# A change to a kernel

A Trainium2 kernel in raw Bass. Each change is traced through the code before it is run; then its result is given, and at the end why.

## The inputs

From the reference program:

~~~python
D_MODEL = 1024
BATCH = 1
SEQ = 256
DEPTH = 2
N_MIXERS = 2
N_SB_LAYERS = (DEPTH + 1) // 2
N_MLA_LAYERS = DEPTH // 2
Q_BLOCK = 128
EPS = 1e-6
SB_HEADS = 16
SB_HEAD_DIM = D_MODEL // SB_HEADS
MLA_HEADS = 16
MLA_Q_LORA = 256
MLA_KV_LORA = 128
MLA_NOPE_DIM = 64
MLA_ROPE_DIM = 32
MLA_V_DIM = 64
ROPE_THETA = 10000.0
D_FF = 2816
FFN_RESIDUAL_WEIGHT = 0.5
N_NORMS_PER_LAYER = 6
N_A_LAYERS = DEPTH // 2
N_B_LAYERS = DEPTH - N_A_LAYERS
M_HEADS = 4
M_DV = D_MODEL // M_HEADS
M_DK = M_DV // 2
M_CHUNK = 64
GATE_CAP = 15.0
M_QK_W = M_HEADS * M_DK
M_V_W = M_HEADS * M_DV
M_IN_COLS = 2 * M_QK_W + 2 * M_V_W + 2 * M_HEADS
M_SPLITS = [M_QK_W, 2 * M_QK_W, 2 * M_QK_W + M_V_W, 2 * M_QK_W + 2 * M_V_W, 2 * M_QK_W + 2 * M_V_W + M_HEADS]
A_HEAD_DIM = 64
A_Q_HEADS = D_MODEL // A_HEAD_DIM
A_KV_HEADS = 4
A_GROUP = A_Q_HEADS // A_KV_HEADS
WINDOW = 128
ROPE_DIM = A_HEAD_DIM // 4
ROPE_THETA_2 = 500000.0
D_FF_2 = 4 * D_MODEL
PLE_DIM = 256
LN_EPS = 1e-5
def setup_inputs(seed=0):
    out = dict(first_inputs(seed))
    for name, value in second_inputs(seed + 1).items():
        if name != "x":
            out[name + "_2"] = value
    return out
def setup_inputs(seed=0):
    import zlib
    import numpy as np
    out = dict(_drawn_inputs(seed))
    spreads = {}
    factors = {'a_b_igate_2': 64.0,
     'a_head_norm_g_2': 36.907,
     'kv_b_2': 8.0,
     'b_b_q_2': 50.167,
     'b_sinks_2': 8.0,
     'b_b_o_2': 4.262,
     'ple_b_gate_2': 8.0}
    for name, (base, spread) in spreads.items():
        noise = np.random.default_rng([zlib.crc32(name.encode()), seed]).standard_normal(out[name].shape)
        drawn = base * np.exp(spread * noise) if base else spread * noise
        out[name] = __import__('jax').numpy.asarray(drawn.astype(out[name].dtype))
    for name, factor in factors.items():
        out[name] = (out[name] * factor).astype(out[name].dtype)
    return out
~~~

## The kernel

This version passes the check below. Parts that the changes do not touch are left out, as marked.

~~~python
from contextlib import ExitStack
import numpy as np
import concourse.bass as bass
from concourse import mybir
F32 = mybir.dt.float32
F32R = mybir.dt.float32r
I32 = mybir.dt.int32
ALU = mybir.AluOpType
ACT = mybir.ActivationFunctionType
AX = mybir.AxisListType
P = 128
S = 256
T = S // P
D = 1024
KD = D // P
BANK = 512
RAW = 2
RING = 4
UNIT = 2048
# ... lines 20 to 26 left out
HEADS = 16
HD = 64
PAIRS = HEADS // 2
QB = 3 * P
# ... lines 31 to 36 left out
M_HEADS = 4
M_DK = 128
M_DV = 256
# ... lines 40 to 49 left out
class Chain:
# ... lines 51 to 56 left out
    def count(self, ins):
        self.n += 1
        ins.then_inc(self.sem, 1)
def inverse_frequencies(theta, width):
    return (np.float32(theta) ** (-(np.arange(0, width, 2, dtype=np.float32) / np.float32(width)))).astype(np.float32)
def build(nc, a, out):
    ctx = ExitStack()
    with ctx:
# ... lines 65 to 69 left out
        xn = sb("scratch_rows", [P, T, D])
        xT = sb("turned_halves", [P, 2, KD, S], F32R)
        xTh, xTl = xT[:, 0], xT[:, 1]
        raw = sb("weights_raw", [P, RAW, UNIT])
        whi = sb("weights_high", [P, RING, UNIT], F32R)
        wlo = sb("weights_low", [P, RING, UNIT], F32R)
# ... lines 76 to 85 left out
        with nc.sbuf_tensor("work_front", [P, 9216], F32), nc.sbuf_tensor("softplus_halves", [P, 2, 4, QB], F32R) as halves, \
                nc.sbuf_tensor("exact_masks", [P, 4, P], F32R) as sb_masks:
            sb_high, sb_low = halves[:, 0], halves[:, 1]
        work = sb("work", [P, 13312])
        probs_T = sb("probs_turned", [P, 2, QB])
        neg_tri = sb("minus_lower", [P, P])
        neg_ones = sb("minus_ones", [P, P])
# ... lines 93 to 103 left out
        att_stat = sb("attention_stat", [P, 5, 2 * HEADS])
# ... lines 105 to 107 left out
        acc = ctx.enter_context(nc.psum_tensor("acc", [P, T, D], F32))
        wk = ctx.enter_context(nc.psum_tensor("wk", [P, 4, BANK], F32))
# ... lines 110 to 115 left out
        unit_done = sem("unit_done")
# ... lines 117 to 126 left out
        var_ready = sem("variance_ready")
        dev_ready = sem("deviation_ready")
# ... lines 129 to 186 left out
        plan, at = [], 0
# ... lines 188 to 210 left out
        def slot(tensor, u, k):
            return ring(tensor, u).rearrange("p (k n) -> p k n", k=k)
        NARROW = {}
        for name, U, _ in plan:
# ... lines 215 to 237 left out
        def column_half(c):
            return slice(c * BANK, (c + 1) * BANK)
# ... lines 240 to 247 left out
        sb_q = work[:, 0:2048].rearrange("p (j s) -> p j s", s=S)
        sb_k = work[:, 2048:4096].rearrange("p (j s) -> p j s", s=S)
        sb_v = work[:, 4096:6144].rearrange("p (t d) -> p t d", t=T)
        sb_a = work[:, 6144:6144 + 4 * QB].rearrange("p (b n) -> p b n", b=4)
        sb_e = work[:, 7680:7680 + 4 * QB].rearrange("p (b n) -> p b n", b=4)
        mla_q = work[:, 0:3072].rearrange("p (t h w) -> p t h w", t=T, h=HEADS)
        mla_qT = work[0:MLA_W, 3072:7168].rearrange("p (h s) -> p h s", s=S)
        mla_kT = work[0:MLA_W, 7168:11264].rearrange("p (h s) -> p h s", s=S)
        mla_v = work[:, 11264:13312].rearrange("p (t d) -> p t d", t=T)
        swa_q = work[:, 0:2048].rearrange("p (t h w) -> p t h w", t=T, h=HEADS)
        swa_kv = work[:, 2048:3072].rearrange("p (t n) -> p t n", t=T)
        swa_qT = work[:, 3072:5120].rearrange("p (j s) -> p j s", s=S)
        swa_kT = work[:, 7168:7680].rearrange("p (a s) -> p a s", s=S)
        swa_pairs = swa_q.rearrange("p t (j e) w -> p t j (e w)", e=2)
        hid_flat = hid.rearrange("p b n -> p (b n)")
        def head(name, n):
            return 8 * (n // 8) + 4 * (n % 2) + n % 8 // 2 if name == "swa" else n
        def raised(name, h):
# ... lines 266 to 279 stand in the diff
        ml_inv, ml_var, ml_half, ml_rs, ml_scale = [
            ml_small[:, c:c + 8] for c in (112, 120, 128, 136, 144)]
# ... lines 282 to 294 stand in the diff
        cos2 = trig[:, 80:96].rearrange("p (t n) -> p t n", t=T)
        NMAX, SUMS, RECIP, SINKX, SMALL = range(5)
        ATT = ("rows_kept_v", "roped", "fill_ready", "fill_a", "fill_v", "v_kept", "scores_ready",
               "max_ready", "probs_ready", "probs_turned", "probs_kept", "out_ready", "sum_read")
        mla_s = {n: sem("mla_" + n) for n in ATT + ("in_ready", "q_rows", "v_first", "k_copied", "squares", "c_scaled", "c_read",
                                                    "c_rows", "cq_turned", "k_kept", "ckv_turned", "cq_high", "ckv_high", "cq_kept",
                                                    "ckv_kept")}
        swa_s = {n: sem("swa_" + n) for n in ATT + ("scores_read", "roped_v", "sink_exp")}
        p_loaded = sem("ple_rows_loaded")
        ple_s = {n: sem("ple_" + n) for n in ("turned", "high", "kept", "biased", "gate", "projected", "half_projected", "times")}
        half_ready = sem("last_half_ready")
        whole = work[:, 12288:12800]
        ple_rows = work[:, 12800:13312].rearrange("p (t n) -> p t n", t=T)
        def sb_out(j, r=slice(0, S)):
            if j < 6:
                return hTh[:, j // 2, j % 2, r], hTl[:, j // 2, j % 2, r]
            return xTh[:, j, r], xTl[:, j, r]
        def sb_rows(n):
            return wk[:, n, :] if n < 2 else acc[:, n % 2, BANK:D]
        def rope(E, order, rows, sin, cos, n, at, tiles=range(T)):
# ... lines 315 to 317 left out
            prods = [work[:, at + j * size:at + (j + 1) * size]
                     .rearrange("p (t h n) -> p t h n", t=T, h=heads) for j in range(4)]
            x1, x2 = rows[:, :, :, 0:n], rows[:, :, :, n:2 * n]
            for t in tiles:
                c = cos[:, t, :].unsqueeze(1).broadcast_to([P, heads, n])
                s_ = sin[:, t, :].unsqueeze(1).broadcast_to([P, heads, n])
                for dst, src, by in ((0, x1, c), (1, x2, s_), (2, x2, c), (3, x1, s_)):
                    last = E.tensor_tensor(prods[dst][:, t], src[:, t], by, ALU.mult)
                    if not (t == tiles[-1] and dst == 3):
                        order.count(last)
            order.link(last)
            for t in tiles:
                last = E.tensor_tensor(x1[:, t], prods[0][:, t], prods[1][:, t], ALU.subtract)
                order.count(last)
                last = E.tensor_tensor(x2[:, t], prods[2][:, t], prods[3][:, t], ALU.add)
# ... lines 333 to 341 left out
        def _(sp):
            opened = []
            def load(u, src, k, n):
# ... lines 345 to 350 left out
                if raw_at[u] == RAW:
                    for name, at, _ in plan:
                        if name in ("sb", "mla", "mlstm") and (raw_before[u] or 0) < at < u:
                            sp.wait_ge(*((sbs["out_ready"], HEADS) if name == "sb" else (mixed, MIXED_AT[name] + 2 * T)))
                sp.dma_start(slot(raw, u, k)[:, :, 0:n], src).then_inc(landed[raw_at[u]], 16)
# ... lines 356 to 438 left out
            sp.dma_start(out_d[:, 1, BANK:D], x[:, 1, BANK:D]).then_inc(out_stored, 16)
            sp.wait_ge(out_stored, 48)
        @block.gpsimd
        def _(pool):
# ... lines 443 to 452 left out
            nc.gpsimd.memset(neg_ones[:, :], -1.0).then_inc(pool_chain, 1)
# ... lines 454 to 459 left out
            for col, theta, width in ((0, 10000.0, ROPE), (16, 500000.0, ROPE2)):
                for j, f in enumerate(inverse_frequencies(theta, width)):
                    ins = nc.gpsimd.memset(inv_freq[:, col + j:col + j + 1], float(f))
                    ins.then_inc(freq_ready, 1)
# ... lines 464 to 473 left out
            for j, b in enumerate(("a_b_igate_2", "a_b_fgate_2")):
                pool.dma_start(gate_bias[j * M_HEADS:(j + 1) * M_HEADS, 0:1],
                               a[b][0].rearrange("(h o) -> h o", o=1)).then_inc(ml["bias_loaded"], 16)
            pool.dma_start(sinks[:, :], a["b_sinks_2"][0].partition_broadcast(P)).then_inc(sinks_loaded, 16)
            def mla_stage():
                pool.wait_ge(trig_ready, 1)
                pool.wait_ge(mla_s["ckv_kept"], 4)
                pool.dma_start(mla_kT[NOPE:MLA_W, 1:HEADS, :],
                               mla_kT[NOPE:MLA_W, 0:1, :].broadcast_to([ROPE, HEADS - 1, S])).then_inc(mla_s["k_copied"], 16)
            def mlstm_stage(s, nv):
                if s:
# ... lines 485 to 490 stand in the diff
                sel = ml_select.rearrange("p (h n) -> p h n", n=P)
                nc.gpsimd.affine_select(out=sel, in_=sel, compare_op=ALU.not_equal, fill=-1.0, base=0,
                                        pattern=[[-1, M_HEADS], [0, P]], channel_multiplier=1).then_inc(ml["consts"], 1)
                pool.wait_ge(vec_loaded[nv % 3], 16 * (nv // 3 + 1))
                for t in range(T):
                    pool.wait_ge(ml["o_kept"], t + 1)
                    nc.gpsimd.tensor_tensor(ml_gate[:, t, :], ml_gate[:, t, :], vec[:, nv % 3, :],
                                            ALU.mult).then_inc(ml["gated"], 1)
            def swa_stage():
# ... lines 500 to 531 left out
        def _(pe):
            def wait_unit(u):
                pe.wait_ge(unit_ready, u + 1)
            def product(dst, left, right, first, last):
                (lh, ll), (rh, rl) = left, right
                nc.tensor.matmul(dst, lh, rh, start=first, stop=False)
                nc.tensor.matmul(dst, lh, rl, start=False, stop=False)
                return nc.tensor.matmul(dst, ll, rh, start=False, stop=last)
            fresh, mix_fresh = [None] * T, [None]
            def turn_half(name, c):
                for t in range(T):
                    pe.wait_ge(mixed, MIXED_AT[name] + T * c + t + 1)
                    for k in range(4 * c, 4 * c + 4):
                        at = (k % 2) * S + t * P
# ... lines 546 to 571 left out
            def pair_rows(dst, b, t, weights, k0):
                r = slice(t * P, (t + 1) * P)
                wait_turned(b, t, turned_high)
                for k in (2 * b, 2 * b + 1):
                    wh, wl = weights(k - k0)
# ... lines 577 to 584 left out
            def half_up(u, h, bank):
                wh, wl = slot(whi, u, 8), slot(wlo, u, 8)
# ... lines 587 to 591 left out
            def group_up(u, bank):
                wait_unit(u)
                half_up(u, 0, bank)
                half_up(u, 1, bank).then_inc(unit_done, 1)
            def joined_half(u, h, bank):
                wh, wl = slot(whi, u, 8), slot(wlo, u, 8)
# ... lines 598 to 610 left out
            def high_rows(dst, t, weights, pairs, k0):
                r = slice(t * P, (t + 1) * P)
                for b in pairs:
                    wait_turned(b, t, turned_high)
                    for k in (2 * b, 2 * b + 1):
                        wh, wl = weights(k - k0)
# ... lines 617 to 626 left out
            def group_piece(u, j, apart):
                wh, wl = slot(whi, u + j, 8), slot(wlo, u + j, 8)
                return (lambda t: acc[:, t, j * apart:j * apart + GW]), (lambda k: (wh[:, k, :], wl[:, k, :])), range(KD // 2), 0
            def tile_piece(u, j, dst, n):
                wh, wl = slot(whi, u + j, 4), slot(wlo, u + j, 4)
# ... lines 632 to 661 left out
            def open_joint(u, turn_second):
                both = slice(u % RING, u % RING + 2)
                wh = whi[:, both, :].rearrange("p u (k n) -> p k u n", k=8)
                wl = wlo[:, both, :].rearrange("p u (k n) -> p k u n", k=8)
# ... lines 666 to 681 left out
            def down_tile(u, b, t, first, last):
                wh, wl = slot(whi, u, 2), slot(wlo, u, 2)
# ... lines 684 to 709 left out
            def row_tile(u, dst, k0, t, n):
                wh, wl = slot(whi, u, 4), slot(wlo, u, 4)
                for b in (k0 // 2, k0 // 2 + 1):
                    mm = pair_rows(dst, b, t, lambda k: (wh[:, k, 0:n], wl[:, k, 0:n]), k0)
# ... lines 714 to 728 left out
                                mm.then_inc(result, 1)
                    else:
                        for h in range(2):
                            wait_unit(u + h)
                            for t in range(T):
                                mm = row_tile(u + h, dst(t, c), 4 * h, t, n)
                            mm.then_inc(unit_done, 1)
            def out_product(U, name, o):
                mix_fresh[0] = o
# ... lines 738 to 744 stand in the diff
                            mm.then_inc(unit_done, 1)
                        if (c, t) == ((1, 0) if name == "mlstm" else (0, 1)):
                            turn_half(name, 1)
                for t in range(T):
                    for c in range(2):
                        if t == 0:
                            wait_unit(U + 2 + c)
                        mm = row_tile(U + 2 + c, acc[:, t, c * BANK:(c + 1) * BANK], 4, t, BANK)
                        if t == T - 1:
# ... lines 754 to 758 left out
            def ffn(U, H, turn_second, between):
# ... lines 760 to 771 left out
                for r in range(2, FG):
# ... lines 773 to 779 left out
                    else:
                        group_up(up, 2)
# ... lines 782 to 812 left out
            def sb_stage(U, turn_second):
                row_product(U, lambda t, c: acc[:, t, c * BANK:(c + 1) * BANK], turn_second=turn_second)
                def group(n, half):
                    if half == 0:
                        wait_unit(U + 4 + n)
                        if n >= 4:
                            pe.wait_ge(sbs["k_kept" if n % 2 else "q_kept"], n // 2)
                    wh, wl = slot(whi, U + 4 + n, 8), slot(wlo, U + 4 + n, 8)
# ... lines 821 to 826 left out
                def out_tile(u, c, k0, t):
                    wait_unit(u)
                    wh, wl = slot(whi, u, 4), slot(wlo, u, 4)
# ... lines 830 to 833 left out
                def scores(p):
                    pe.wait_ge(sbs["q_kept"], p // 2 + 1)
                    pe.wait_ge(sbs["k_kept"], p // 2 + 1)
                    if p >= 2:
                        pe.wait_ge(sbs["weights_ready"], 2 * p - 2)
# ... lines 839 to 858 left out
                def values(p):
                    pe.wait_ge(sbs["weights_ready"], 2 * p + 2)
# ... lines 861 to 866 left out
                    for o, w, at in heads:
                        nc.tensor.matmul(o[:, P:S], sb_v[:, 1, at:at + HD], w[:, S:QB], start=False, stop=True,
                                         skip_group_check=True).then_inc(sbs["out_ready"], 1)
# ... lines 870 to 874 left out
                pe.wait_ge(sbs["v_kept"], 1)
# ... lines 876 to 936 left out
                    nc.tensor.matmul(acc[:, 1, c], p[:, S:QB], v(h, 1), start=False, stop=True).then_inc(sm["out_ready"], 1)
# ... lines 938 to 958 left out
            def mla_stage(U, turn_second):
# ... lines 960 to 974 left out
                def q_tile(u, t, dsts):
                    wait_unit(u)
                    wh, wl = slot(whi, u, 2), slot(wlo, u, 2)
# ... lines 978 to 1023 left out
                wh, wl = whi[:, u % RING, :], wlo[:, u % RING, :]
                for j in range(PAIRS):
# ... lines 1026 to 1028 left out
                    if f >= 6:
                        pe.wait_ge(mla_s["k_kept"], f - 5)
# ... lines 1031 to 1035 left out
                def v_tile(t):
                    wh, wl = slot(whi, u, HEADS), slot(wlo, u, HEADS)
# ... lines 1038 to 1045 left out
                def q_bank_free(f):
                    if f < 14:
                        pe.wait_ge(mla_s["k_kept"], f - 5)
# ... lines 1049 to 1054 left out
                def scores(h):
# ... lines 1056 to 1065 left out
                    nc.tensor.matmul(s[:, P:QB], q[:, P:S], k, start=True, stop=True).then_inc(mla_s["scores_ready"], 1)
# ... lines 1067 to 1079 left out
            def mlstm_stage(U, turn_second, o):
# ... lines 1081 to 1083 left out
                wh, wl = slot(whi, u, 8), slot(wlo, u, 8)
                for k in range(KD):
                    mm = product(wk[0:8, 0, 0:S], (wh[:, k, 0:8], wl[:, k, 0:8]), (xTh[:, k, :], xTl[:, k, :]), k == 0, k == KD - 1)
                mm.then_inc(unit_done, 1)
                group_up(U + 5, 1)
                group_up(U + 6, 2)
                pe.wait_ge(ml["gates_ready"], 1)
                for j, rows in enumerate((ML_PRE, ML_FORGET)):
                    mm = nc.tensor.matmul(wk[0:M_HEADS, 3, j * S:(j + 1) * S], ident[0:8, j * M_HEADS:(j + 1) * M_HEADS], rows,
# ... lines 1093 to 1099 stand in the diff
                for j, rows in enumerate((ML_G, ML_FLOOR)):
                    for t in range(T):
# ... lines 1102 to 1114 stand in the diff
                    nc.tensor.matmul(z[:, S:QB], k[:, P:S], q[:, P:S], start=True, stop=True).then_inc(ml["scores_ready"], 1)
# ... lines 1116 to 1133 stand in the diff
                for h in range(M_HEADS):
                    scores(h)
                v_unit(1)
                v_unit(2)
                pe.wait_ge(ml["v_kept"], 1)
                outputs(0)
                outputs(1)
                v_unit(3)
                turn_half("mlstm", 0)
                pe.wait_ge(ml["v_kept"], 2)
                outputs(2)
                outputs(3)
            def swa_stage(U, turn_second):
                pe.wait_ge(ple_s["times"], 1)
                row_product(U, lambda t, c: acc[:, t, BANK:D], halves=1, turn_second=turn_second, by_unit=True)
                row_product(U + 2, lambda t, c: acc[:, t, 0:BANK], halves=1)
                pe.wait_ge(swa_s["rows_kept_v"], 1)
                def second_half(h, t):
                    return row_tile(U + 4 + h, acc[:, t, BANK:D], 4 * h, t, BANK)
# ... lines 1153 to 1169 left out
                def scores(p):
# ... lines 1171 to 1178 left out
                    for s, q, kk in heads:
                        nc.tensor.matmul(s[:, P:QB], q[:, P:S], kk, start=True, stop=True,
                                         skip_group_check=True).then_inc(swa_s["scores_ready"], 1)
                def turn_late():
                    pe.wait_ge(swa_s["roped"], 2)
                    for b in range(2):
                        for e in range(2):
                            for t in range(T):
                                at = BANK + e * S + t * P
# ... lines 1188 to 1190 left out
            def ple_stage(U, n, turn_second):
# ... lines 1192 to 1194 left out
                wh, wl = slot(whi, u, 2), slot(wlo, u, 2)
# ... lines 1196 to 1252 left out
        def _(act):
            chain = Chain(act, act_chain)
            A = nc.scalar.activation
            next_unit, sums, first_sums, halves = [0], [0], [0], [0]
            def split(u):
# ... lines 1258 to 1260 left out
                A(part(whi, u), part(raw, u), ACT.Copy).then_inc(high_ready, 1)
# ... lines 1262 to 1265 left out
            def root_mean_square(src, t, at, half=False):
                sums[0] += 1
                A(xn[:, t, :], src, ACT.Square, accum_out=stat[:, at:at + 1]).then_inc(squared, 1)
                act.wait_ge(squared, sums[0])
                A(stat[:, at + 2:at + 3], stat[:, at:at + 1], ACT.Sqrt, scale=(4.0 if half else 1.0) / D,
                  bias=eps[:, 1:2] if half else eps[:, 0:1]).then_inc(std_ready, 1)
            def square_halves(t, src, waits, at, scale):
                for c in range(2):
                    act.wait_ge(*waits[c])
                    if c == 0:
                        A(xn[:, t, column_half(c)], src[:, column_half(c)], ACT.Square,
                          accum_out=stat[:, 34 + at:35 + at]).then_inc(half_squared, 1)
                    else:
                        sums[0] += 1
                        A(xn[:, t, column_half(c)], src[:, column_half(c)], ACT.Square, accum_out=stat[:, at:at + 1]).then_inc(squared, 1)
# ... lines 1281 to 1283 left out
                A(stat[:, at + 2:at + 3], stat[:, at:at + 1], ACT.Sqrt, scale=scale / D,
                  bias=stat[:, 40 + at:41 + at]).then_inc(std_ready, 1)
            def keep_turned(m, gain, t, pairs=range(KD // 2)):
                r = slice(t * P, (t + 1) * P)
                for b in pairs:
# ... lines 1289 to 1292 left out
                    else:
                        for k in (2 * b, 2 * b + 1):
                            ins = A(xTh[:, k, r], wk[:, b, t * S + (k % 2) * P:t * S + (k % 2 + 1) * P], ACT.Copy,
# ... lines 1296 to 1473 left out
            def attention(name, o, sm, sink):
# ... lines 1475 to 1481 left out
                for h in range(HEADS):
                    act.wait_ge(sm["max_ready"], h + 1)
                    for t, c in ((0, slice(0, P)), (1, slice(P, QB))):
                        e, at = raised(name, h)[:, c], 2 * head(name, h) + t
                        ins = A(e, e, ACT.Exp, bias=att_stat[:, NMAX, at:at + 1], accum_out=att_stat[:, SUMS, at:at + 1])
# ... lines 1487 to 1499 left out
            def mla_stage(U, o):
# ... lines 1501 to 1509 left out
                def keep_cq(t):
                    act.wait_ge(mla_s["cq_turned"], t + 1)
                    for k in range(2):
                        ins = A(xTh[:, k, t * P:(t + 1) * P], wk[:, 0, k * S + t * P:k * S + (t + 1) * P], ACT.Copy,
# ... lines 1514 to 1635 left out
        def _(dve):
# ... lines 1637 to 1646 left out
            def split_half(u, c):
# ... lines 1648 to 1650 left out
                ins = V.tensor_tensor(ring(wlo, u)[:, k], ring(raw, u)[:, k], ring(whi, u)[:, k].bitcast(F32), ALU.subtract)
# ... lines 1652 to 1654 left out
            def keep_turned(m, gain, t, pairs=range(KD // 2)):
                r = slice(t * P, (t + 1) * P)
                for b in pairs:
# ... lines 1658 to 1661 left out
                    else:
                        for k in (2 * b, 2 * b + 1):
                            ins = V.scalar_tensor_tensor(xTl[:, k, r], wk[:, b, t * S + (k % 2) * P:t * S + (k % 2 + 1) * P],
# ... lines 1665 to 1677 left out
            def scale_rows(t):
# ... lines 1679 to 1681 left out
                if t == 0:
                    ins = V.tensor_scalar(scales[:, :], ident[:, :], y, None, ALU.mult)
                else:
                    ins = V.tensor_scalar(xn[:, t, :], x[:, t, :], y, None, ALU.mult)
# ... lines 1686 to 1827 left out
            def sb_stage(U):
# ... lines 1829 to 1850 left out
                for m, mask in enumerate((neg_tri, neg_ones, ident, later)):
                    ins = V.tensor_copy(sb_masks[:, m, :], mask[:, :])
# ... lines 1853 to 1855 left out
                for t in range(T):
                    ins = V.tensor_copy(sb_v[:, t, :], acc[:, t, :])
# ... lines 1858 to 1885 left out
            def attention(name, o, U, sm, scale, bias, sink, after_two):
                def maxima(h):
                    dve.wait_ge(sm["scores_ready"], h + 1)
# ... lines 1889 to 1894 left out
                    V.tensor_reduce(both[:, 1:2], e[:, P:QB], AX.X, ALU.max, negate=True).then_inc(sm["max_ready"], 1)
                def pair_maxima(p):
                    dve.wait_ge(sm["scores_ready"], 2 * p + 2)
                    if p >= 2:
                        dve.wait_ge(sm["probs_turned"], 2 * p - 2)
                    at = (2 * p) % 4 * QB
                    e = hid_flat[:, at:at + 2 * QB].rearrange("p (e n) -> p e n", e=2)
                    V.scalar_tensor_tensor(e, wk[:, 0:2, 0:QB], scale, bias[:, :].unsqueeze(1).broadcast_to([P, 2, QB]),
                                           ALU.mult, ALU.add).then_inc(sm["scores_read"], 2)
# ... lines 1904 to 1916 left out
                def outputs(c):
                    dve.wait_ge(sm["out_ready"], 8 * c + 8)
# ... lines 1919 to 1924 left out
                    for t in range(T):
                        ins = V.tensor_tensor(xn[:, t, c * BANK:(c + 1) * BANK].rearrange("p (h w) -> p h w", w=HD),
                                              acc[:, t, c * BANK:(c + 1) * BANK].rearrange("p (h w) -> p h w", w=HD),
                                              r[:, :, t:t + 1].broadcast_to([P, 8, HD]), ALU.mult)
                        ins.then_inc(mixed, 1)
                for h in range(HEADS):
# ... lines 1931 to 1938 left out
                    if sink and h == 7:
                        dve.wait_ge(sm["fill_ready"], 5)
                        V.tensor_copy(swa_qT[:, 6:8, :], acc[:, 1, BANK:D].rearrange("p (e s) -> p e s", e=2)).then_inc(sm["fill_v"], 1)
# ... lines 1942 to 1948 left out
            def mla_stage(U, outs):
                k_rows = xn[:, :, 3 * P + NOPE:3 * P + MLA_W]
                def scale_cq(t):
                    dve.wait_ge(mla_s["squares"], 2 * t + 2)
                    chain.link(V.reciprocal(stat[:, 28 + 2 * t:30 + 2 * t], stat[:, 20 + 2 * t:22 + 2 * t]))
                    V.tensor_scalar(xn[:, t, 0:Q_LORA], acc[:, t, 0:Q_LORA], stat[:, 28 + 2 * t:29 + 2 * t],
                                    None, ALU.mult).then_inc(mla_s["c_scaled"], 1)
                def read_ckv(t):
                    chain.count(V.memset(xn[:, t, 3 * P:3 * P + NOPE], 0.0))
                    chain.count(V.tensor_copy(k_rows[:, t], acc[:, t, 3 * P:MLA_IN]))
                    V.tensor_scalar(xn[:, t, Q_LORA:3 * P], acc[:, t, Q_LORA:3 * P], stat[:, 29 + 2 * t:30 + 2 * t],
                                    None, ALU.mult).then_inc(mla_s["c_read"], 1)
# ... lines 1961 to 1964 left out
                def lows_cq(t):
                    r = slice(t * P, (t + 1) * P)
                    dve.wait_ge(mla_s["cq_high"], t + 1)
                    for k in range(2):
                        V.scalar_tensor_tensor(xTl[:, k, r], wk[:, 0, k * S + t * P:k * S + (t + 1) * P],
                                               gain_cols[:, 96 + k:97 + k], xTh[:, k, r].bitcast(F32),
                                               ALU.mult, ALU.subtract).then_inc(mla_s["cq_kept"], 1)
                def lows_ckv(t):
                    r = slice(t * P, (t + 1) * P)
                    dve.wait_ge(mla_s["ckv_high"], t + 1)
                    V.scalar_tensor_tensor(xTl[:, 2, r], wk[:, 1, r], gain_cols[:, 98:99], xTh[:, 2, r].bitcast(F32),
                                           ALU.mult, ALU.subtract).then_inc(mla_s["ckv_kept"], 1)
# ... lines 1977 to 1990 left out
                V.tensor_copy(work[:, 1536 + D:1536 + D + BANK], wk[:, 3, :]).then_inc(mla_s["fill_v"], 1)
                V.tensor_copy(work[:, 1536:1536 + D], acc[:, 1, :]).then_inc(mla_s["rows_kept_v"], 1)
# ... lines 1993 to 1997 left out
                def keep_v():
                    dve.wait_ge(unit_done, U + 5)
                    V.tensor_copy(mla_v[:, 1, :], acc[:, 1, :]).then_inc(mla_s["v_kept"], 1)
# ... lines 2001 to 2003 left out
            def mlstm_stage(U, outs):
# ... lines 2005 to 2009 left out
                chain.link(V.tensor_scalar(ML_PRE, ML_PRE, GATE_CAP, None, ALU.mult))
                V.tensor_scalar(ML_LOG.bitcast(I32), ML_PRE.bitcast(I32), 0x7fffffff, None,
                                ALU.bitwise_and).then_inc(ml["abs"], 1)
                split_to(U + 7)
                dve.wait_ge(ml["log"], 1)
                V.scalar_tensor_tensor(ML_FORGET, ML_PRE, 0.0, ML_LOG, ALU.min, ALU.subtract).then_inc(ml["gates_ready"], 1)
                chain.link(V.memset(ML_ONES, 1.0))
                split_to(U + 8)
                dve.wait_ge(ml["gates_turned"], 1)
                chain.link(V.tensor_tensor_scan(ML_F, ML_ONES, wk[0:M_HEADS, 3, S:2 * S], 0.0, ALU.mult, ALU.add))
                chain.link(V.tensor_tensor(ML_G, wk[0:M_HEADS, 3, 0:S], ML_F, ALU.subtract))
                chain.link(V.tensor_tensor_scan(ML_M, ML_G, ML_G, 0.0, ALU.max, ALU.max))
                V.tensor_tensor(ML_FLOOR, ML_F, ML_M, ALU.add).then_inc(ml["m_ready"], 1)
                split_to(U + 9)
                dve.wait_ge(ml["cols_turned"], 1)
# ... lines 2025 to 2031 stand in the diff
                    V.scalar_tensor_tensor(e[:, S:QB], minus_m[:, P:S], ml_cols[:, 0, 1, h:h + 1], ml_bound[:, S:QB],
                                           ALU.add, ALU.min).then_inc(ml["bounded"], 1)
# ... lines 2034 to 2056 stand in the diff
                    chain.link(V.reciprocal(den, den))
                    var = ml_var[:, 4 * p:4 * p + 4].rearrange("p (h t) -> p h t", t=T)
                    chain.link(V.tensor_tensor(var, ml_moments[:, 2 * p:2 * p + 2, :, 1], den, ALU.mult))
                    V.tensor_tensor(var, var, den, ALU.mult).then_inc(ml["var_ready"], 1)
# ... lines 2061 to 2068 stand in the diff
                    chain.link(V.tensor_tensor(ml_scale[:, n], ml_rs[:, n], ml_inv[:, n], ALU.mult))
                    for t in range(T):
                        for h in (2 * p, 2 * p + 1):
                            c, j = slice(h * M_DV, (h + 1) * M_DV), T * h + t
                            ins = V.tensor_scalar(xn[:, t, c], xn[:, t, c], ml_scale[:, j:j + 1], None, ALU.mult)
                            ins.then_inc(mixed, 1) if h % 2 else chain.count(ins)
                split_to(U + 10)
                keep_k(0)
                keep_k(1)
                split_to(U + 11)
                for h in range(M_HEADS):
                    dve.wait_ge(ml["decay_ready"], h + 1)
                    dve.wait_ge(ml["scores_ready"], h + 1)
                    V.tensor_tensor(ml_scores[:, h, :], wk[:, h, 0:QB], ml_decay[:, h, :],
                                    ALU.mult).then_inc(ml["weights_ready"], 1)
# ... lines 2084 to 2094 left out
            def swa_stage(U, outs, nv):
# ... lines 2096 to 2098 left out
                for t in range(T):
                    ins = V.tensor_tensor(swa_kv[:, t, :], acc[:, t, BANK:D], vec[:, nv % 3, 0:BANK], ALU.add)
                ins.then_inc(swa_s["rows_kept_v"], 1)
# ... lines 2102 to 2104 left out
                def keep_rows(c):
                    dve.wait_ge(unit_done, U + 4 + 2 * c)
                    n = slice(c * BANK, (c + 1) * BANK)
                    for t in range(T):
                        ins = V.tensor_tensor(swa_q[:, t, 8 * c:8 * c + 8, :].rearrange("p (i e) w -> p e i w", e=2),
# ... lines 2110 to 2113 left out
                    ins.then_inc(swa_s["rows_kept_v"], 1)
# ... lines 2115 to 2126 left out
            def leave_norm(s, U, norms, nv, bias, m, moments):
# ... lines 2128 to 2136 left out
                def normalize(t):
# ... lines 2138 to 2140 left out
                    if t and moments:
                        dve.wait_ge(dev_ready, T * norms + t + 1)
                    else:
                        V.bn_aggr(mean_var, halves).then_inc(var_ready, 1)
                        dve.wait_ge(var_ready, T * norms + t + 1)
                    chain.link(V.scalar_tensor_tensor(row, row, mean_var[:, 0:1], vec[:, nv % 3, :],
                                                      ALU.add if t and moments else ALU.subtract, ALU.mult))
                    dve.wait_ge(dev_ready, T * norms + t + 1)
                    y = stat[:, 8 + t:9 + t]
                    chain.link(V.reciprocal(y, stat[:, 2 + t:3 + t]))
                    for c, ready in enumerate((x_half, x_ready)):
                        n = column_half(c)
                        V.scalar_tensor_tensor(row[:, n], row[:, n], y, vec[:, (nv + 1) % 3, n], ALU.mult, ALU.add).then_inc(ready, 1)
# ... lines 2154 to 2176 left out
            def leave_ple(s, U, n, nv, m):
                dve.wait_ge(vec_loaded[nv % 3], 16 * (nv // 3 + 1))
                for t in range(T):
# ... lines 2180 to 2183 left out
                    V.tensor_tensor(xn[:, t, :], acc[:, t, :], vec[:, nv % 3, :], ALU.add).then_inc(ple_s["biased"], 1)
# ... lines 2185 to 2194 left out
                def add(t):
                    V.tensor_tensor(x[:, t, :], x[:, t, :], xn[:, t, :], ALU.add).then_inc(x_ready, 1)
                chain.link(times(0))
                add(0)
                if U == TOTAL:
                    dve.wait_ge(ple_s["gate"], T * n + 2)
                    for c, done in enumerate((half_ready, x_ready)):
# ... lines 2202 to 2207 left out
                        V.tensor_tensor(x[:, 1, q], x[:, 1, q], xn[:, 1, q], ALU.add).then_inc(done, 1)
# ... lines 2209 to 2297 left out
~~~

## The check

Each version is built for the chip and then run in the instruction-level simulator with its race detector on. The run must end, and the outputs must be finite and agree with the reference within bounds. A version can fail by a data race, a semaphore race, a deadlock, NaN or inf, wrong values, a read of memory that it has not written, or a refusal by the build. The simulator fills memory that was never written with NaN and refuses most reads of bytes that still belong to an earlier tile. The race detector takes semaphore waits and drains, with what follows from them, as order. Queue order serves between TensorE's matmuls and transposes, except in the row-tile case below; on another engine it does not order a compute instruction's write after an earlier compute instruction's read, whatever the distance. It also counts as data races, when nothing orders them, two engines on one PSUM bank and 32-partition quadrant, reads included; two matmuls from different row tiles of one tiling mode into one bank and quadrant; and two Pool instructions in which different Q7 cores both read or both write the same 16 partitions, the cores being counted from each operand's start partition. A wait on an engine's compute instruction covers its earlier compute instructions. Most reads of SBUF or PSUM bytes last written under another tensor's name are refused, padding included.

## Change 1, to the kernel above

~~~diff
--- before.py
+++ after.py
@@ -266,14 +266,15 @@
             return hid_flat[:, (h % 4) * QB:(h % 4 + 1) * QB] if name == "swa" else hid[:, h % 3, 0:QB]
         ml_q = work[:, 0:1024].rearrange("p (h s) -> p h s", s=S)
         ml_k = work[:, 1024:2048].rearrange("p (h s) -> p h s", s=S)
-        ml_v = work[:, 2048:4096].rearrange("p (t d) -> p t d", t=T)
+        ML_VW = M_DV + 1
+        ml_v = work[:, 11008:11008 + T * M_HEADS * ML_VW].rearrange("p (t h w) -> p t h w", t=T, w=ML_VW)
         ml_gate = work[:, 4096:6144].rearrange("p (t d) -> p t d", t=T)
         ml_scores = work[:, 6144:7680].rearrange("p (h n) -> p h n", n=QB)
         ml_decay = work[:, 7680:9216].rearrange("p (h n) -> p h n", n=QB)
-        ml_bound = work[:, 9216:9600]
-        ml_select = work[0:M_HEADS, 9600:10112]
-        ML_ONES, ML_F, ML_G, ML_M, ML_FLOOR = [work[0:M_HEADS, c:c + S] for c in range(10112, 10112 + 5 * S, S)]
-        ml_small = work[:, 11392:11392 + 152]
+        ml_bound = probs_T[:, 0, :]
+        ml_select = work[0:M_HEADS, 10496:11008]
+        ML_ONES, ML_F, ML_G, ML_M, ML_FLOOR = [work[0:M_HEADS, c:c + S] for c in range(9216, 9216 + 5 * S, S)]
+        ml_small = att_stat.rearrange("p a b -> p (a b)")[:, 0:152]
         ML_PRE, ML_LOG, ML_FORGET = [work[0:2 * M_HEADS, c:c + S] for c in range(6144, 6144 + 3 * S, S)]
         ml_cols = ml_small[:, 32:48].rearrange("p (c t h) -> p c t h", c=2, t=T)
         ml_moments = ml_small[:, 96:112].rearrange("p (h t c) -> p h t c", t=T, c=2)
@@ -282,13 +283,13 @@
         ml = {n: sem("mlstm_" + n) for n in (
             "consts", "bias_loaded", "o_kept", "gated", "biased", "tanh", "abs", "log", "gates_ready", "gates_turned",
             "m_ready", "floor_ready", "cols_turned", "spread", "cols_kept", "bounded", "decay_ready", "q_kept", "k_kept",
-            "v_kept", "scores_ready", "weights_ready", "out_ready", "den_read", "var_ready", "dev_ready")}
+            "v_kept", "scores_ready", "weights_ready", "out_ready", "den_read", "out_read", "var_ready", "dev_ready")}
         def ml_out(h, t):
-            return acc[:, t, h * M_DV:(h + 1) * M_DV] if h < 2 else wk[:, h, t * M_DV:(t + 1) * M_DV]
-        def ml_den(p):
-            if p == 0:
-                return wk[:, 0:2, QB:QB + T]
-            return acc[:, 0, BANK:BANK + 2 * T].rearrange("p (h t) -> p h t", t=T)
+            at = BANK * (h // 2)
+            return wk[:, 2 * (h // 2) + t, 0:ML_VW] if h % 2 else acc[:, t, at:at + ML_VW]
+        def ml_den(h):
+            at = BANK * (h // 2) + M_DV
+            return wk[:, 2 * (h // 2):2 * (h // 2) + T, M_DV] if h % 2 else acc[:, :, at]
         sin1 = trig[:, 0:32].rearrange("p (t n) -> p t n", t=T)
         sin2 = trig[:, 32:48].rearrange("p (t n) -> p t n", t=T)
         cos1 = trig[:, 48:80].rearrange("p (t n) -> p t n", t=T)
@@ -485,6 +486,7 @@
                     pool.wait_ge(x_ready, T * s)
                 order.count(nc.gpsimd.memset(ml_bound, 0.0))
                 order.link(nc.gpsimd.memset(ml_select, 0.0))
+                nc.gpsimd.memset(ml_v[:, :, :, M_DV:ML_VW], -1.0).then_inc(ml["consts"], 1)
                 d = diagonal(ml_bound)
                 nc.gpsimd.affine_select(out=d, in_=d, compare_op=ALU.is_ge, fill=MASKED, base=0,
                                         pattern=[[0, 2], [1, P]], channel_multiplier=-1).then_inc(ml["consts"], 1)
@@ -738,7 +740,7 @@
                 for c in range(2):
                     wait_unit(U + c)
                     if name == "mlstm" and c:
-                        pe.wait_ge(ml["den_read"], 2)
+                        pe.wait_ge(ml["out_read"], 1)
                     for t in range(T):
                         mm = row_tile(U + c, acc[:, t, c * BANK:(c + 1) * BANK], 0, t, BANK)
                         if t == T - 1:
@@ -1093,7 +1095,7 @@
                                           start=True, stop=True)
                 mm.then_inc(ml["gates_turned"], 1)
                 group_up(U + 7, 0)
-                pe.wait_ge(ml["consts"], 2)
+                pe.wait_ge(ml["consts"], 3)
                 pe.wait_ge(ml["m_ready"], 1)
                 pe.wait_ge(ml["floor_ready"], 1)
                 pe.wait_ge(ml["q_kept"], 2)
@@ -1102,13 +1104,20 @@
                         mm = nc.tensor.transpose(wk[:, 3, 8 * j + 4 * t:8 * j + 4 * t + 4], rows[:, t * P:(t + 1) * P],
                                                  ident[0:M_HEADS, 0:M_HEADS])
                 mm.then_inc(ml["cols_turned"], 1)
-                for h in range(M_HEADS):
-                    mm = nc.tensor.matmul(wk[:, 1 + h // 2, (h % 2) * S:(h % 2 + 1) * S],
-                                          ml_select[:, h * P:(h + 1) * P], ML_M, start=True, stop=True)
-                    if h % 2:
-                        mm.then_inc(ml["spread"], 1)
-                pe.wait_ge(ml["cols_kept"], 1)
-                group_up(U + 8, 3)
+                pe.wait_ge(ml["o_kept"], T)
+                wait_unit(U + 8)
+                wh, wl = slot(whi, U + 8, 8), slot(wlo, U + 8, 8)
+                for half in range(2):
+                    c = slice(half * P, (half + 1) * P)
+                    for k in range(KD):
+                        mm = product(acc[:, 0, BANK + half * S:BANK + (half + 1) * S], (wh[:, k, c], wl[:, k, c]),
+                                     (xTh[:, k, :], xTl[:, k, :]), k == 0, k == KD - 1)
+                        if half and k == KD - 1:
+                            mm.then_inc(unit_done, 1)
+                        if k % 4 == 2:
+                            h = 2 * half + k // 4
+                            nc.tensor.matmul(wk[:, 1 + h // 2, (h % 2) * S:(h % 2 + 1) * S], ml_select[:, h * P:(h + 1) * P], ML_M,
+                                             start=True, stop=True).then_inc(ml["spread"], 1)
                 def scores(h):
                     z, q, k = wk[:, h, :], ml_q[:, h, :], ml_k[:, h, :]
                     nc.tensor.matmul(z[:, 0:S], k[:, 0:P], q, start=True, stop=True)
@@ -1116,18 +1125,15 @@
                 def outputs(h):
                     pe.wait_ge(ml["weights_ready"], h + 1)
                     w = ml_scores[:, h, :]
-                    for rhs, dst in ((lambda t: ml_v[:, t, h * M_DV:(h + 1) * M_DV], lambda t: ml_out(h, t)),
-                                     (lambda t: neg_ones[:, 0:1], lambda t: ml_den(h // 2)[:, h % 2, t:t + 1])):
-                        nc.tensor.matmul(dst(0), w[:, 0:P], rhs(0), start=True, stop=True)
-                        nc.tensor.matmul(dst(1), w[:, P:S], rhs(0), start=True, stop=False)
-                        mm = nc.tensor.matmul(dst(1), w[:, S:QB], rhs(1), start=False, stop=True)
-                    mm.then_inc(ml["out_ready"], 1)
+                    nc.tensor.matmul(ml_out(h, 0), w[:, 0:P], ml_v[:, 0, h, :], start=True, stop=True)
+                    nc.tensor.matmul(ml_out(h, 1), w[:, P:S], ml_v[:, 0, h, :], start=True, stop=False)
+                    nc.tensor.matmul(ml_out(h, 1), w[:, S:QB], ml_v[:, 1, h, :], start=False,
+                                     stop=True).then_inc(ml["out_ready"], 1)
                 def v_unit(n):
                     wait_unit(U + 9 + n)
                     for t in range(T):
                         mm = row_tile(U + 9 + n, acc[:, t, (n // 2) * BANK:(n // 2 + 1) * BANK], 4 * (n % 2), t, BANK)
                     mm.then_inc(unit_done, 1)
-                pe.wait_ge(ml["o_kept"], T)
                 v_unit(0)
                 pe.wait_ge(ml["k_kept"], 2)
                 pe.wait_ge(ml["bounded"], M_HEADS)
@@ -2025,7 +2031,7 @@
                 V.tensor_copy(ml_small[:, 32:48], wk[:, 3, 0:16]).then_inc(ml["cols_kept"], 1)
                 dve.wait_ge(ml["cols_kept"], 1)
                 for h in range(M_HEADS):
-                    dve.wait_ge(ml["spread"], h // 2 + 1)
+                    dve.wait_ge(ml["spread"], h + 1)
                     minus_m = wk[:, 1 + h // 2, (h % 2) * S:(h % 2 + 1) * S]
                     e = ml_decay[:, h, :]
                     V.scalar_tensor_tensor(e[:, 0:S], minus_m, ml_cols[:, 0, 0, h:h + 1], ml_bound[:, 0:S], ALU.add, ALU.min)
@@ -2034,23 +2040,24 @@
                 def keep_k(j):
                     dve.wait_ge(unit_done, U + 8 + j)
                     V.tensor_copy(ml_k[:, 2 * j:2 * j + 2, :].rearrange("p h s -> p (h s)"),
-                                  wk[:, 3 * j, :]).then_inc(ml["k_kept"], 1)
+                                  acc[:, 0, BANK:D] if j else wk[:, 0, :]).then_inc(ml["k_kept"], 1)
                 def keep_v(c):
                     dve.wait_ge(unit_done, U + 11 + 2 * c)
                     n = slice(c * BANK, (c + 1) * BANK)
                     for t in range(T):
-                        ins = V.tensor_copy(ml_v[:, t, n], acc[:, t, n])
+                        ins = V.tensor_copy(ml_v[:, t, 2 * c:2 * c + 2, 0:M_DV], acc[:, t, n].rearrange("p (h w) -> p h w", w=M_DV))
                     ins.then_inc(ml["v_kept"], 1)
                 def normalize(p):
                     dve.wait_ge(ml["out_ready"], 2 * p + 2)
                     js = range(4 * p, 4 * p + 4)
                     for j in js:
-                        chain.count(V.bn_stats(ml_small[:, 48 + 6 * j:54 + 6 * j], ml_out(j // T, j % T)))
+                        chain.count(V.bn_stats(ml_small[:, 48 + 6 * j:54 + 6 * j], ml_out(j // T, j % T)[:, 0:M_DV]))
                     den = ml_inv[:, 4 * p:4 * p + 4].rearrange("p (h t) -> p h t", t=T)
-                    V.tensor_scalar(den.bitcast(I32), ml_den(p).bitcast(I32), 0x7fffffff, None,
-                                    ALU.bitwise_and).then_inc(ml["den_read"], 1)
+                    for e in range(2):
+                        V.tensor_scalar(den[:, e, :].bitcast(I32), ml_den(2 * p + e).bitcast(I32), 0x7fffffff, None,
+                                        ALU.bitwise_and).then_inc(ml["den_read"], 1)
                     dve.wait_ge(dve_chain, chain.n)
-                    dve.wait_ge(ml["den_read"], p + 1)
+                    dve.wait_ge(ml["den_read"], 2 * p + 2)
                     for j in js:
                         chain.count(V.bn_aggr(ml_small[:, 96 + 2 * j:98 + 2 * j], ml_small[:, 48 + 6 * j:54 + 6 * j]))
                     chain.link(V.tensor_tensor(den, den, ml_cols[:, 1, :, 2 * p:2 * p + 2].rearrange("p t h -> p h t"), ALU.max))
@@ -2061,8 +2068,12 @@
                     for j in js:
                         h, t = j // T, j % T
                         c = slice(h * M_DV, (h + 1) * M_DV)
-                        chain.count(V.scalar_tensor_tensor(xn[:, t, c], ml_out(h, t), ml_moments[:, h, t, 0:1],
-                                                           ml_gate[:, t, c], ALU.subtract, ALU.mult))
+                        ins = V.scalar_tensor_tensor(xn[:, t, c], ml_out(h, t)[:, 0:M_DV], ml_moments[:, h, t, 0:1],
+                                                     ml_gate[:, t, c], ALU.subtract, ALU.mult)
+                        if (h, t) == (2, 1):
+                            ins.then_inc(ml["out_read"], 1)
+                        else:
+                            chain.count(ins)
                     dve.wait_ge(ml["dev_ready"], p + 1)
                     n = slice(4 * p, 4 * p + 4)
                     chain.link(V.reciprocal(ml_rs[:, n], ml_half[:, n]))
~~~

### Trace

1. Hunks in order.
- Layout: `ml_v` becomes [P,T,4,257] at `work` 11008; `ml_bound` moves to `probs_T[:,0,:]`; `ML_ONES..ML_FLOOR` to 9216; `ml_select` to 10496; `ml_small` to `att_stat`.
- New semaphore `out_read`; `ml_out` is 257 wide, in `acc` for even heads and `wk` for odd; `ml_den` is column 256.
- Pool: memset of -1 into `ml_v`, one more `consts` increment.
- `out_product`: waits `out_read` 1 instead of `den_read` 2.
- PE: `consts` 3.
- PE: the U+8 product goes to `acc[:,0,BANK:D]`, interleaved with the four spread matmuls; `spread` counts per head; `o_kept` wait moves up; `cols_kept` wait removed.
- PE `outputs`: three matmuls, the denominator inside them.
- DVE: `spread` wait is `h + 1`.
- DVE `keep_k`, `keep_v`, `normalize`: new sources; `den_read` counts two per pair.
- DVE: `out_read` replaces one chain count.

2. SBUF layout. `ml_v` holds 2·4·257 = 2056 columns, 11008..13064, inside 13312. The rows occupy 9216..10496, `ml_select` 10496..11008, with no overlap. `att_stat` has 160 columns for 152; `probs_T[:,0,:]` is 384, the old width of `ml_bound`. All stay under the name of the tensor they slice, and Pool's memset writes `ml_bound` before `consts`.

3. Does `ml_v` collide with `whole` (12288..12800) or `ple_rows` (12800..13312)? The -1 columns sit at 11008 + 257·i + 256: 11264, 11521, 11778, 12035, 12292, 12549, 12806, 13063. Two fall in `whole`, two in `ple_rows`, and `keep_v(1)` writes 12807..13062. The passing code also has `mla_v` over 11264..13312, so a `ple_rows` load before the MLA stage would be overwritten there. The lines that load `ple_rows` and use `whole` are left out, so this cannot be settled from the print.

4. Pool memset. It follows `pool.wait_ge(x_ready, T * s)` and touches bytes that no neighbouring Pool instruction touches. `consts` receives three increments from one engine, and PE waits for all 3 before `outputs` reads `ml_v`. DVE's `keep_v` writes columns 0:256 only, beside the -1 column. Any other waiter on `consts` is not printed; DVE's read of `ml_bound` follows `spread`, which follows PE's wait for 3.

5. PSUM banks. `acc` is [P,2,1024] fp32: `acc[:,0,0:512]`, `acc[:,0,512:1024]`, `acc[:,1,0:512]`, `acc[:,1,512:1024]` are four banks. `wk[:,n,:]` is one bank each. The U+8 product writes only the second `acc` bank, half 0 in columns 512..768 and half 1 in 768..1024. The spread matmuls write `wk` banks 1 and 2, so their `start=True` clears no bits in the product's bank. Half 1's start clears the bank's bits after half 0 has finished, and the data stays. The bank's earlier reader is covered by `pe.wait_ge(ml["o_kept"], T)`, now placed before the product.

6. Timing of the spread matmuls. With `k % 4 == 2` and `h = 2 * half + k // 4`:
- half 0, k=2: h=0, `wk[:,1,0:256]`, `spread` = 1.
- half 0, k=6: h=1, `wk[:,1,256:512]`, `spread` = 2.
- half 1, k=2: h=2, `wk[:,2,0:256]`, `spread` = 3.
- half 1, k=6: h=3, `wk[:,2,256:512]`, `spread` = 4.
PE has no wait between these four.

7. The reader. For h=0 DVE runs `dve.wait_ge(ml["spread"], h + 1)`, which is met at 1, then reads `minus_m = wk[:, 1, 0:256]` on all 128 partitions in two `scalar_tensor_tensor` instructions. Is PE's h=1 write into `wk[:, 1, 256:512]` ordered with those reads? PE to DVE: `spread` ≥ 1 covers the h=0 matmul and earlier ones only. DVE's other wait here is `cols_kept`, its own copy after `cols_turned`, which precedes every spread matmul. `split_to(U + 9)` comes before the `cols_turned` wait; it cannot wait for the `unit_done` of U+8's last product unless its unprinted body says so, and the printed ring has 4 slots, so unit U+8 reuses the slot of U+4. DVE to PE: the reads increment `bounded`, and PE waits on `bounded` only at `pe.wait_ge(ml["bounded"], M_HEADS)`, after `v_unit(0)`. Neither direction orders them.

8. The bytes differ, but the bank and all four quadrants are the same. The Trainium skill, page "PSUM — Partial Sum Buffer", states that two engines on one bank and quadrant collide even at disjoint columns, and that the guard must go by bank rather than by address. The check counts this as a data race. In the old code `spread` rose only `if h % 2`, after both halves of a bank were written, and DVE waited `h // 2 + 1`; that pairing closed the conflict and is gone. The same gap recurs in bank 2: DVE reads h=2 at `spread` = 3 while PE's h=3 write is unordered with it. The missing order does not depend on the schedule.

9. Removed `pe.wait_ge(ml["cols_kept"], 1)`. It guarded `wk` bank 3 for the old `group_up(U + 8, 3)`. The next PE write to bank 3 is `scores(3)`, after the `bounded` wait for 4; those DVE instructions follow `dve.wait_ge(ml["cols_kept"], 1)`, which covers it.

10. `keep_k(1)` reads `acc[:,0,BANK:D]` after `unit_done` U+9, raised by the last product of half 1. Meanwhile `v_unit(0)` writes `acc[:,t,0:512]`, other banks. `v_unit(2)` rewrites the bank after `pe.wait_ge(ml["k_kept"], 2)`.

11. Outputs. h=0 writes `acc[:,t,0:257]` after `v_kept` 1; h=1 writes `wk` banks 0 and 1; h=2 writes `acc[:,t,512:769]` after `v_kept` 2; h=3 writes `wk` banks 2 and 3. 257 columns fit one bank. `outputs(1)` overwrites bank 0 and 1 scores after `weights_ready` 2, and `outputs(3)` banks 2 and 3 after 4. Is `turn_half("mlstm", 0)` writing `wk` under a reader? It waits on `mixed` for both tiles, raised after `normalize(0)` has read h=1. Its destination banks are left out, as are those of the later `turn_half(name, 1)`, which also waits on `mixed`.

12. `normalize`. `ml_den(h)` gives [P,2], matching `den[:, e, :]`; `den_read` reaches 2 and then 4, as `2 * p + 2` asks. `out_read` fires on (2,1), the last read of `acc[:,t,512:769]`, and covers the earlier `bn_stats` and denominator reads before `out_product` rewrites those banks. The dropped chain count is covered by the following `chain.link`, a wait on a later DVE instruction.

13. Weighing. Steps 7 and 8 show a PSUM bank conflict between PE's spread write and DVE's read, unordered on every schedule, first in `wk` bank 1 and then in bank 2. The overlap in step 3 is only a possibility resting on unprinted lines, and would show later or as the same class. Nothing printed points to a build refusal or a deadlock. The expected failure is a data race at the h=0 read of `minus_m`.

Verdict before the run: it fails with a data race (chance of passing: 4 in 100).

### Result

The version failed with a data race.

~~~text
PsumBankConflict: PSUM bank conflict (core 0): DVE READ(wk) and the earlier PE WRITE(wk) both use PSUM bank 5, partitions 0-31, and nothing orders them: the earlier instruction is PE instruction #5494 and engine DVE is only synchronized with PE instructions through #5481.
Prior Instruction I-6853 :  PE Matmult out=[dt.float32@wk_set+768:[[2048, 128], [1, 256]]] in=[dt.float32@work_set+9984:[[13312, 4], [1, 256]], dt.float32@work_set+10624:[[13312, 4], [1, 128]]] start_tensor_calc=True stop_tensor_calc=True tile_size=(32, 128) tile_position=(0, 0)  update:S[mlstm_spread]++1
Current Instruction I-13709 : DVE TensorScalarPtr wait:S[mlstm_spread]>=1 out=[dt.float32@work_set+7680:[[13312, 128], [1, 256]]] in=[dt.float32@wk_set+512:[[2048, 128], [1, 256]], dt.float32@attention_stat_set+32:[[160, 128], [1, 1]], dt.float32@probs_turned_set:[[768, 128], [1, 256]]] op0=AluOpType.add reverse0=False op1=AluOpType.min reverse1=False apply_transpose=False is_tensor_scalar_addr=False is_scalar_tensor_tensor=True is_tensor_tensor_scan=False negate_second_output=False 
~~~

## Trying a fix

Steps 7 and 8 found this. PE #5494 is the h=1 spread write at `wk` column 768; DVE's h=0 read at 512, waiting `spread` >= 1, shares bank 5. Each reader must await both bank writes: 2, then 4. One wait line also mends bank 2.

~~~diff
--- before.py
+++ after.py
@@ -2032,5 +2032,5 @@
                 dve.wait_ge(ml["cols_kept"], 1)
                 for h in range(M_HEADS):
-                    dve.wait_ge(ml["spread"], h + 1)
+                    dve.wait_ge(ml["spread"], 2 * (h // 2) + 2)
                     minus_m = wk[:, 1 + h // 2, (h % 2) * S:(h % 2 + 1) * S]
                     e = ml_decay[:, h, :]
~~~

Heads 0 and 1 now read after both writes to `wk` bank 1, heads 2 and 3 after both to bank 2. PE reaches `spread` 4 without waiting on these reads, so the larger counts bring no cycle, and the interleaving stays. The remaining risk is a second fault: step 3's overlap of `ml_v` with `whole` and `ple_rows` rests on left-out lines. A pass is more likely than not. Chance of passing: 76 in 100.

The patched version passed the check.

The pass confirms that waiting for both heads of a bank closes the conflict, in `wk` bank 1 as in bank 2, with no deadlock behind it; the patched version was not run on a chip. It cures the fault. Given up is only that an even head's read may start before the next head's spread matmul. The overlap in step 3 raised no failure, but its lines stay unprinted, and no other hunk was tested alone.

## Why change 1 failed

The rule is in the check and in the Trainium skill, page "PSUM — Partial Sum Buffer": two engines must be ordered per bank and quadrant, even at disjoint columns. Before the change, the increment under `if h % 2` and the wait `h // 2 + 1` let DVE into a bank only after both heads were written.

A chip would be harmed whenever the accesses overlap: by that page it raises `PSUM_COLLISION`, and colliding readers mostly get wrong data (not run on a chip).

The trace in hindsight. Steps 6 to 8 decided it and hold. Step 7 leaned on the left-out body of `split_to`; the message settles it, since DVE is synchronized only through #5481. The second gap of step 8, in `wk` bank 2, was not reported, and the patched version closes it with the same line. The overlap of `ml_v` with `whole` and `ple_rows` in step 3, and the `turn_half` banks in step 11, rested on left-out lines. The patched version keeps both and passed, so neither failed this check, though the print does not show what orders them. Step 12 leaned on the unprinted `Chain.link`; its counts and its `ml_den` read passed too.

To carry over. When a change makes a PE-to-reader semaphore count finer, such as per head instead of per pair, list the PSUM bank that each increment releases. Check that every later PE write to that bank and quadrant, even at other columns, is ordered with the read: either the reader's wait covers it, or PE waits for the read first.
